# A change to a kernel

A Trainium2 kernel in raw Bass. Each change is traced through the code before it is run; then its result is given, and at the end why.

## The inputs

From the reference program:

~~~python
D_MODEL = 1024
BATCH = 1
SEQ = 512
DEPTH = 1
HEAD_DIM = 64
ATTN_HEADS = 8
ATTN_KV_HEADS = 2
ATTN_GROUP = ATTN_HEADS // ATTN_KV_HEADS
RET_HEADS = 8
ATTN_WIDTH = ATTN_HEADS * HEAD_DIM
KV_WIDTH = ATTN_KV_HEADS * HEAD_DIM
RET_WIDTH = RET_HEADS * HEAD_DIM
MIX_WIDTH = ATTN_WIDTH + RET_WIDTH
IN_PROJ = ATTN_WIDTH + 2 * KV_WIDTH + 4 * RET_WIDTH
WINDOW = 128
BLOCK = 128
RET_CHUNK = 128
ROPE_THETA = 10000.0
D_FF = -(-8 * D_MODEL // (3 * 256)) * 256
EPS = 1e-6
NEG_INF = -1e30
D_FF_2 = 2816
MLSTM_HEADS = 4
MLSTM_DQK = 128
MLSTM_DV = 256
MLSTM_CHUNK = 64
CONV_WIDTH = 4
FOX_HEADS = 16
FOX_DH = 64
FOX_BLOCK = 128
N_MOD = 9
MLSTM_QK = MLSTM_HEADS * MLSTM_DQK
MLSTM_V = MLSTM_HEADS * MLSTM_DV
FOX_W = FOX_HEADS * FOX_DH
MIX_SPLITS = (MLSTM_QK, MLSTM_QK, MLSTM_V, MLSTM_V, MLSTM_HEADS, MLSTM_HEADS, FOX_W, FOX_W, FOX_W, FOX_HEADS, D_MODEL, D_MODEL)
MIX_WIDTH_2 = 2 * MLSTM_QK + 2 * MLSTM_V + 2 * MLSTM_HEADS + 3 * FOX_W + FOX_HEADS + 2 * D_MODEL
def setup_inputs(seed=0):
    out = dict(first_inputs(seed))
    for name, value in second_inputs(seed + 1).items():
        if name != "x":
            out[name + "_2"] = value
    return out
def setup_inputs(seed=0):
    import zlib
    import numpy as np
    out = dict(_drawn_inputs(seed))
    spreads = {}
    factors = {'attn_norm_w': 2.814,
     'q_norm_w': 8.0,
     'k_norm_w': 8.0,
     'attn_sink': 8.0,
     'ret_norm_w': 6.735,
     'ffn_norm_w': 4.19,
     'b_ada_2': 4.579,
     'ffn1_norm_g_2': 8.0,
     'mix_norm_g_2': 8.0,
     'conv_b_2': 64.0,
     'mlstm_norm_g_2': 64.0,
     'fox_q_norm_g_2': 8.0,
     'fox_k_norm_g_2': 8.0,
     'ffn2_norm_g_2': 8.0,
     'conv_w_2': 8.0}
    for name, (base, spread) in spreads.items():
        noise = np.random.default_rng([zlib.crc32(name.encode()), seed]).standard_normal(out[name].shape)
        drawn = base * np.exp(spread * noise) if base else spread * noise
        out[name] = __import__('jax').numpy.asarray(drawn.astype(out[name].dtype))
    for name, factor in factors.items():
        out[name] = (out[name] * factor).astype(out[name].dtype)
    return out
~~~

## The kernel

This version passes the check below. Parts that the changes do not touch are left out, as marked.

~~~python
from contextlib import ExitStack
import numpy as np
import concourse.bass as bass
from concourse import mybir
F32 = mybir.dt.float32
F32R = mybir.dt.float32r
BF16 = mybir.dt.bfloat16
ALU = mybir.AluOpType
ACT = mybir.ActivationFunctionType
AX = mybir.AxisListType
P = 128
S = 512
D = 1024
KC = D // P
NB = S // P
DH = 64
FF = 2816
FC = FF // P
HALF = FC // 2
WC = KC * P
DC = HALF * P
EPS = 1e-6
NEG = -1e30
AH = 8
# ... lines 25 to 33 left out
N_ATT, N_RET, N_OUT, N_FF, N_DOWN = 6, 16, 8, 2 * FC, 16
N_MLSTM, N_FOX, N_MERGE = 6 * MH, 24, 32
SLAB = {}
# ... lines 37 to 41 left out
    SLAB[_name], TILE[_name] = _n, _q
# ... lines 43 to 57 left out
def build(nc, x_in, cols_in, const_in, rel_in, w_in, wd_in, ada_in, c_in, gates_in, out):
    ctx = ExitStack()
    with ctx:
        def sb(name, shape, dt=F32, scope=ctx):
            return scope.enter_context(nc.sbuf_tensor(name, shape, dt))
        sems = {}
        def sem(name):
            if name not in sems:
                sems[name] = ctx.enter_context(nc.semaphore(name))
            return sems[name]
        def primed(count):
            return count + 1
# ... lines 70 to 72 left out
        raw = sb("raw", [P, 2, DC])
        whi = sb("whi", [P, 2, DC], F32R)
        wlo = sb("wlo", [P, 2, DC], F32R)
# ... lines 76 to 79 left out
        ident = sb("ident", [P, P])
        ones = sb("ones", [P, P])
        blk = sb("blk", [P, P])
        identb = sb("identb", [P, P], BF16)
        ge = sb("ge", [P, P])
        geb = sb("geb", [P, P], BF16)
        leb = sb("leb", [P, P], BF16)
        ssum = sb("ssum", [P, S])
        sqn = sb("sqn", [P, 2, S])
        rstd = sb("rstd", [P, S])
        tmp = (sqn[:, 0, :], sqn[:, 1, :], ssum[:])
        gates_raw = sb("gates_raw", [P, KC * 96])
# ... lines 92 to 97 stand in the diff
        acth = sb("acth", [P, FC, S], F32R, ffs)
        actl = sb("actl", [P, FC, S], F32R, ffs)
        gsil = sb("gsil", [P, 2, S], F32, ffs)
        aprod = sb("aprod", [P, 2, S], F32, ffs)
        adaw = sb("adaw", [P, 2, D], F32, ffs)
        crow = sb("crow", [P, D], F32, ffs)
# ... lines 104 to 114 left out
        cos = sb("cos", [P, S], F32, abs_)
        sin = sb("sin", [P, S], F32, abs_)
        rot = sb("rot", [P, P], F32, abs_)
        leconst = sb("leconst", [P, P], F32, abs_)
        rraw = sb("rraw", [P, 2, S], F32, abs_)
        rsq = sb("rsq", [P, S], F32, abs_)
        rr = sb("rr", [P, S], F32, abs_)
        rt = sb("rt", [P, 2, S], F32, abs_)
# ... lines 123 to 129 left out
        vraw = sb("vraw", [P, S], F32, abs_)
        vtok = sb("vtok", [P, NB, P], F32, abs_)
        prob = sb("prob", [P, 2, S], F32, abs_)
        pT = sb("pT", [P, 2, S], F32, abs_)
# ... lines 134 to 196 left out
        bank = [ctx.enter_context(nc.psum_tensor(f"bank{i}", [P, S], F32)) for i in range(8)]
        proj = bank[0:2]
        def c1(name, i=0, rows=slice(0, P)):
            if isinstance(i, int):
                return col[rows, COL[name] + i:COL[name] + i + 1]
            return col[rows, bass.ds(i + COL[name], 1)]
        def chunk(t, m):
            flat = t[:].rearrange("p c s -> p (c s)") if len(t.shape) == 3 else t
            return flat[:, m * S:m * S + S] if isinstance(m, int) else flat[:, bass.ds(m * S, S)]
        BESIDE = (((0, 0, 7),), ((0, 7, 8), (1, 0, 3), 0, (1, 3, 5)), ((1, 5, 8), (2, 0, 2), 1, (2, 2, 3)), ((2, 3, 6), 2, (2, 6, 8)))
        RET_BESIDE = (((0, 0, 8),), ((1, 0, 6),), ((1, 6, 8), (2, 0, 4)), ((2, 4, 8),))
        QT = 1 + AH // 2
# ... lines 209 to 213 left out
            lo, hi = keys(k // 2)
            return (hi - lo + 1) * P
        FIRST = {1: "ff0", 2: "ff1", 3: "mlstm", 4: "ff2"}
        NORM = (1, 2, 4)
        def chunk_free(r, c):
# ... lines 219 to 224 stand in the diff
            for name in PRIMED:
                sp.sem_inc(sem(name), 1)
            def load(n, s, src, width):
                if not isinstance(n, int) or n >= 2:
                    sp.wait_ge(sem("w_lo"), primed(n - 1))
                sp.dma_start(raw[:, s, 0:width], src).then_inc(sem(f"raw_in{s}"), 16)
            def downs_before(n0):
                return sum(N_DOWN for d in ("down0", "down1", "down2") if SLAB[d] < n0)
            def load_wide(i, per, n0, k):
                n = n0 - downs_before(n0) + k
                src = w_in[n] if i is None else w_in[bass.ds(i * per + n, 1)].rearrange("a p n -> (a p) n")
                load(n0 + k if i is None else i * per + (n0 + k), (n0 + k) % 2, src, WC)
            def wide_loop(n0, pairs):
                with sp.Fori(0, pairs) as i:
                    for k in range(2):
                        load_wide(i, 2, n0, k)
            def load_down(run, i, k):
                load(i * 2 + (SLAB[f"down{run}"] + k), k % 2,
                     wd_in[bass.ds(i * 2 + (run * N_DOWN + k), 1)].rearrange("a p n -> (a p) n"), DC)
            def down_loop(run, first=0):
                with sp.Fori(0, N_DOWN // 2 - first) as i:
                    for k in range(2):
# ... lines 247 to 265 stand in the diff
                    sp.dma_start(crow[:], c_in).then_inc(sem("c_in"), 16)
                load_wide(None, 4, SLAB["ff0"], s)
            def load_ada(i, r0, s):
                sp.wait_ge(sem("ada_acc"), primed(i * 4 + (r0 + max(s - 1, 0))))
                sp.dma_start(adaw[:, s % 2, :], ada_in[bass.ds(i * 4 + (r0 + s), 1)].rearrange("a p n -> (a p) n")
                             ).then_inc(sem(f"ada_in{s % 2}"), 16)
            with sp.Fori(0, ADA0) as i:
                for s in range(4):
                    load_wide(i, 4, SLAB["ff0"] + 4, s)
                    load_ada(i, 0, s)
            wide_loop(SLAB["ff0"] + 4 * (ADA0 + 1), (N_FF - 4 * (ADA0 + 1)) // 2)
# ... lines 277 to 292 left out
            with sp.Fori(0, KC // 2) as i:
                for s in range(2):
                    sp.wait_ge(sem(f"evac{s}"), primed(i + (base + 1)))
                    sp.dma_start(out[:, bass.ds(i * (2 * S) + s * S, S)], chunk(h, i * 2 + s)).then_inc(sem("stored"), 16)
            sp.wait_ge(sem("stored"), 16 * KC)
        @block.gpsimd
        def _(pool):
            def low_loop(n0, count, width):
                with pool.Fori(0, count // 2) as i:
                    for s in range(2):
                        pool.wait_ge(sem("w_hi"), i * 2 + (n0 + s + 1))
                        nc.gpsimd.tensor_tensor(wlo[:, s, 0:width], raw[:, s, 0:width], whi[:, s, 0:width].bitcast(F32),
                                                ALU.subtract).then_inc(sem("w_lo"), 1)
            def after_norm(r):
                n = SLAB[FIRST[r]]
                if r == 3:
                    pool.wait_ge(sem("w_lo"), primed(n + 3))
                    pool.wait_ge(sem("w_hi"), n + 4)
                    nc.gpsimd.tensor_tensor(wlo[:, 1, 0:WC], raw[:, 1, 0:WC], whi[:, 1, 0:WC].bitcast(F32),
# ... lines 312 to 318 stand in the diff
            low_loop(SLAB["ff1"], 2, WC)
            after_norm(2)
            low_loop(SLAB["ff1"] + 4, N_FF - 4, WC)
            low_loop(SLAB["down1"], N_DOWN, DC)
            low_loop(SLAB["mlstm"], 2, WC)
            after_norm(3)
            low_loop(SLAB["mlstm"] + 4, SLAB["ff2"] + 2 - SLAB["mlstm"] - 4, WC)
            after_norm(4)
            low_loop(SLAB["ff2"] + 4, N_FF - 4, WC)
            low_loop(SLAB["down2"], N_DOWN, DC)
        @block.tensor
        def _(pe):
            def slab(n, s, b, uses, ih, il, chunks, first=True, last=True, ready=None, part=None):
                lo, hi = part or (0, len(chunks))
                if lo == 0:
                    pe.wait_ge(sem("w_lo"), primed(n + 1))
                if lo == 0 and first:
                    pe.wait_ge(sem(f"evac{b}"), primed(uses))
                for j in range(lo, hi):
                    k = chunks[j]
                    if ready:
                        pe.wait_ge(sem(ready[0]), primed(ready[1] + k + 1))
                    W = slice(j * P, j * P + P)
                    for a, (w, v) in enumerate(((whi, ih), (whi, il), (wlo, ih))):
                        mm = nc.tensor.matmul(proj[b][:], w[:, s, W], v[:, k, :], start=first and j == 0 and a == 0,
                                              stop=last and j == len(chunks) - 1 and a == 2, skip_group_check=True)
                if hi == len(chunks):
                    mm.then_inc(sem("mm_done"), 1)
# ... lines 347 to 358 stand in the diff
                    if j == 0:
                        pe.wait_ge(sem("z_lo"), primed(KC * r + k + 1))
                        if k == 2:
                            norm_sum(r)
                            if r > 1:
                                pe.wait_ge(sem("shifts"), r - 1)
                        if k == 4:
                            norm_sum_last(r)
                    if r > 1:
                        for a, w in enumerate((hi, lo)):
                            nc.tensor.matmul(bank[5][0:rows, at:at + 2], w(k), shs[:, r - 2, k, :], start=k == 0 and a == 0,
                                             stop=k == KC - 1 and a == 1, skip_group_check=True)
                    for a, (w, v) in enumerate(((hi, xh), (hi, xl), (lo, xh))):
                        mm = nc.tensor.matmul(dst, w(k), v[:, k, :], start=k == 0 and a == 0, stop=k == KC - 1 and a == 2,
                                              skip_group_check=True)
# ... lines 374 to 377 left out
            def unscaled_slab(r, s, dst, at, j):
                pe.wait_ge(sem("w_lo"), primed(SLAB[FIRST[r]] + s + 1))
                unscaled(r, lambda k: whi[:, s, k * P:(k + 1) * P], lambda k: wlo[:, s, k * P:(k + 1) * P], dst, at, j, "mm_done")
            def down(run):
                with pe.Fori(0, KC // 2) as i:
                    for s in range(2):
                        for f in range(2):
                            n = i * 4 + (SLAB[f"down{run}"] + 2 * s + f)
                            slab(n, f, s, i + (TILE[f"down{run}"] + s) // 2, acth, actl,
                                 range(f * HALF, f * HALF + HALF), first=f == 0, last=f == 1,
                                 ready=("act_lo", run * FC))
            def transpose_values(src, dst_bank, done):
                for b in range(NB):
                    tr = nc.tensor.transpose(dst_bank[:, b * P:(b + 1) * P], src[:, b * P:(b + 1) * P], ident[:])
# ... lines 392 to 400 stand in the diff
                W = window(2 * b)
                if b > 0:
                    pe.wait_ge(sem("probs"), t * 8 + 2 * b)
                elif t == 0:
                    pe.wait_ge(sem("rope_out"), primed(2))
# ... lines 406 to 408 left out
                for e in range(2):
                    H = slice(e * DH, e * DH + DH)
                    nc.tensor.matmul(bank[2 + e][:, 0:W], qall[H, t, b * P:(b + 1) * P], kf[H, C], start=True, stop=False, skip_group_check=True)
                for e in range(2):
                    dst = bank[2 + e]
# ... lines 414 to 417 left out
                    nc.tensor.matmul(dst[:, W:W + 1], ident[:], c1("sink", t + e * (AH // 2)), start=True, stop=True,
                                     skip_group_check=True).then_inc(sem("scores"), 1)
# ... lines 420 to 424 left out
                    pe.wait_ge(sem("rope_out"), primed(t * 2 + QT))
# ... lines 426 to 428 left out
            def win_values(t, b):
# ... lines 430 to 436 left out
                for j in range(hi - lo + 1):
                    for e in range(2):
                        H = slice(e * DH, e * DH + DH)
# ... lines 440 to 445 left out
                    pe.wait_ge(sem("rope_out"), primed(t * 2 + QT))
                else:
                    pe.wait_ge(sem("rope_part"), t * 4 + (2 * QT + 1))
                nc.tensor.matmul(bank[4][:], rot[:], rraw[:, j, :], start=True, stop=True).then_inc(sem("rope_rot"), 1)
            def ret_keys_turn(t):
                pe.wait_ge(sem("rope_out"), primed(t * 2 + (QT + 2)))
# ... lines 452 to 454 left out
            def ret_scores():
                for b in range(NB):
                    for e in range(2):
                        H, B = slice(e * DH, e * DH + DH), slice(b * P, (b + 1) * P)
# ... lines 459 to 461 left out
            def ret_states(t):
# ... lines 463 to 465 left out
                for e in range(2):
                    for b in range(NB):
                        mm = nc.tensor.matmul(kv[:, e, :, b], kz[:, b, e, :], rvtok[:, b, e * DH:e * DH + DH], start=True, stop=True,
                                              skip_group_check=True)
                mm.then_inc(sem("ret_kv"), 1)
            def ret_inner(t):
                pe.wait_ge(sem("ret_decayed"), t * 2 + 2)
                for b in range(NB):
                    for e in range(2):
                        H, B = slice(e * DH, e * DH + DH), slice(b * P, (b + 1) * P)
                        nc.tensor.matmul(bank[4][H, B], rvtok[:, b, H], prob[:, e, B], start=b == 0, stop=False, skip_group_check=True)
            def ret_cross(t):
# ... lines 478 to 480 left out
                for c in range(NB):
                    for e in range(2):
                        H, C = slice(e * DH, e * DH + DH), slice(c * P, (c + 1) * P)
                        at = 1 + e * NB * DH + c
# ... lines 485 to 491 left out
            def mixing_step(t, more=True):
                for b in range(NB):
# ... lines 494 to 506 left out
                    else:
                        for j, lo, hi in RET_BESIDE[b]:
                            wide("ret", t, 4, j, part=(lo, hi))
# ... lines 510 to 515 left out
                transpose_values(vraw, bank[4], "vT")
                wide("ret", t, 4, 3, part=(0, 5))
                ret_states(t)
                ret_inner(t)
                if more:
# ... lines 521 to 538 stand in the diff
            pe.wait_ge(sem("evac1"), primed(N_ATT // 2))
            transpose_values(vraw, bank[4], "vT")
            for t in range(AH // 2 - 1):
                mixing_step(t)
            mixing_step(AH // 2 - 1, more=False)
            for s, lo, hi in ((0, 0, 2), (0, 2, KC - 1), (1, 0, KC // 2), (0, KC - 1, KC), (1, KC // 2, KC)):
                if (s, lo) == (0, 2):
                    ret_sum(AH // 2 - 1)
                wide("out", 0, 2, s, ready=("y_lo", 0), ih=yh, il=yl, part=(lo, hi))
            with pe.Fori(0, N_OUT // 2 - 1) as i:
                for s in range(2):
                    wide("out", i, 2, s + 2, ih=yh, il=yl)
# ... lines 551 to 624 left out
            def fox_scores(t, tt, b):
# ... lines 626 to 630 left out
                for e in range(2):
                    H = slice(e * DH, e * DH + DH)
                    nc.tensor.matmul(bank[2 + e][:, 0:W], fq[H, tt, b * P:W], fk[H, tt, 0:W], start=True, stop=False,
                                     skip_group_check=True)
                for e in range(2):
                    H = slice(e * DH, e * DH + DH)
                    nc.tensor.matmul(bank[2 + e][:, 0:W], selp[H, tt, :], fsp[H, 0:W], start=False, stop=False,
                                     skip_group_check=True)
                for e in range(2):
                    nc.tensor.matmul(bank[2 + e][:, W - P:W], identb[:], leb[:], start=False, stop=True,
                                     skip_group_check=True).then_inc(sem("scores"), 1)
# ... lines 642 to 648 left out
            def fox_values(t, b):
# ... lines 650 to 653 left out
                for j in range(b + 1):
                    for e in range(2):
                        H = slice(e * DH, e * DH + DH)
# ... lines 657 to 715 left out
        def _(act):
            def split(i, per, n0, k, width):
                s = (n0 + k) % 2
                act.wait_ge(sem(f"raw_in{s}"), i * (8 * per) + ((n0 + k) // 2 * 16 + 16))
                if not isinstance(i, int) or i * per + n0 + k >= 2:
                    act.wait_ge(sem("mm_done"), i * per + (n0 + k - 1))
                nc.scalar.activation(whi[:, s, 0:width], raw[:, s, 0:width], ACT.Copy).then_inc(sem("w_hi"), 1)
# ... lines 723 to 736 left out
            def matmuls(n):
                act.wait_ge(sem("mm_done"), n)
            def square_chunk(r, m, k):
                if r > 0 or m > 1:
                    act.wait_ge(sem("ssum"), primed(m + ((KC - 1) * r - 1)))
                nc.scalar.activation(sqn[:, k, :], chunk(h, m), ACT.Square).then_inc(sem("sq"), 1)
            def inverse_root(name, i, src, dst, width):
                nc.scalar.activation(dst, src, ACT.Ln, scale=1.0 / width, bias=epsc[:]).then_inc(sem(name + "_ln"), 1)
                act.wait_ge(sem(name + "_ln"), i + 1)
                nc.scalar.activation(dst, dst, ACT.Exp, scale=-0.5).then_inc(sem(name + "_rstd"), 1)
            def z_high(r, m, weight):
                nc.scalar.activation(chunk(xh, m), chunk(h, m), ACT.Identity, scale=weight(m)).then_inc(sem("z_hi"), 1)
            def norm(r, shift=None, splits={}):
                act.wait_ge(sem("norm_sum"), primed(r + 1))
                inverse_root("norm", r, bank[6][:], rstd[:], D)
                for c in range(KC):
# ... lines 753 to 757 left out
                    if shift is None:
                        nc.scalar.activation(xh[:, c, :], tmp[c % 3], ACT.Copy).then_inc(sem("x_hi"), 1)
                        continue
                    sh = modc[:, shift * KC + c:shift * KC + c + 1]
                    nc.scalar.activation(xh[:, c, :], tmp[c % 3], ACT.Identity, bias=sh).then_inc(sem("x_hi"), 1)
            act.preload_act_table_set("natural_log_exp_and_others")
            act.wait_ge(sem("ones"), 1)
            def attn_weight(m):
                return c1("attn_norm", m)
            act.wait_ge(sem("cols_in"), 16)
            split(0, 2, 0, 0, WC)
            for c in range(KC):
# ... lines 770 to 792 stand in the diff
                if k >= 2:
                    act.wait_ge(sem("pT_ready"), t * 8 + (k - 1))
                st = stat[:, e, :]
                W = window(k) + 1
                nc.scalar.activation(prob[:, e, 0:W], bank[2 + e][:, 0:W], ACT.Exp, bias=st[:, 1:2],
                                     accum_out=st[:, 2:3]).then_inc(sem("probs"), 1)
            def win_copy(t, k):
# ... lines 800 to 802 left out
                nc.scalar.activation(pT[:, k % 2, 0:window(k)], bank[5 + k % 2][:, 0:window(k)],
                                     ACT.Copy).then_inc(sem("pT_copied"), 1)
            def ret_bands(t):
                act.wait_ge(sem("decay_log"), t * 4 + 4)
                nc.scalar.activation(band[:], band[:], ACT.Exp).then_inc(sem("decay"), 1)
            def ret_query_decays(t):
                for d in range(2):
                    at = (t * 2 + d) * P
                    nc.scalar.activation(xi[:, at:at + P], rel[:, (2 + d) * P:(3 + d) * P], ACT.Exp,
                                         scale=lgp[:, d * 4 + t:d * 4 + t + 1]).then_inc(sem("ret_consts"), 1)
            def ret_key_decays():
                for d in range(2):
                    H = slice(d * DH, d * DH + DH)
                    nc.scalar.activation(zeta[:, d * RH:(d + 1) * RH], lg[:, d * RH:(d + 1) * RH], ACT.Exp,
                                         scale=rel[:, 4 * P + d:4 * P + d + 1]).then_inc(sem("ret_consts"), 1)
# ... lines 818 to 821 left out
            def mixing_step(t, more=True, tail=True):
# ... lines 823 to 837 left out
                nc.scalar.activation(chunk(yh, t * 2), bank[7][:], ACT.Copy).then_inc(sem("y_hi"), 1)
                split(t, 4, n, 4, WC)
                act.wait_ge(sem("vT"), t + 2)
                nc.scalar.activation(rvtok[:].rearrange("p b n -> p (b n)"), bank[4][:], ACT.Copy).then_inc(sem("vtok"), 1)
                if more:
                    win_exps(t + 1, 0)
                    win_exps(t + 1, 1)
                act.preload_act_table(ACT.Silu)
                act.wait_ge(sem("evac1"), primed(t * 2 + (TILE["ret"] // 2 + 2)))
                nc.scalar.activation(rsil[:], rsil[:], ACT.Silu).then_inc(sem("ret_sil"), 1)
                split(t, 4, n, 5, WC)
                act.preload_act_table_set("natural_log_exp_and_others")
# ... lines 850 to 866 stand in the diff
            nc.scalar.activation(vtok[:].rearrange("p b n -> p (b n)"), bank[4][:], ACT.Copy).then_inc(sem("vtok"), 1)
            mixing_step(0, tail=False)
            with act.Fori(0, AH // 2 - 2) as i:
                mixing_step(i + 1)
            mixing_step(AH // 2 - 1, more=False)
            ret_roots(AH // 2 - 1)
            def square_added(r, name, i, s, weight):
                act.wait_ge(sem(f"evac{s}"), primed(i + ((TILE[name] + s) // 2 + 1)))
                square_chunk(r, i * 2 + s, s)
# ... lines 876 to 898 left out
                        act.wait_ge(sem("evac1"), primed(i * 2 + (TILE[f"ff{run}"] // 2 + 2 * i0 + jj + 1)))
# ... lines 900 to 918 left out
                act.wait_ge(sem("evac1"), primed(TILE[f"ff{run}"] // 2 + 2))
# ... lines 920 to 947 left out
            def conv_tile(hd, j, i, s):
                matmuls(i * 6 + (SLAB["mlstm"] + s + 1))
                act.wait_ge(sem("m_conv"), primed(hd * 2))
                nc.scalar.activation(qz[:, j, CONV - 1:], proj[j][:], ACT.Identity,
                                     bias=c1("b_mlstm", i * 6 + s)).then_inc(sem(f"evac{j}"), 1)
                split(i, 6, SLAB["mlstm"], s + 2, WC)
# ... lines 954 to 959 left out
            def mlstm_head(hd, more=True, first=False):
                n = SLAB["mlstm"]
                for j in range(2):
                    matmuls(hd * 6 + (n + j + 3))
                    act.wait_ge(sem("m_turned"), primed(hd * 2))
                    nc.scalar.activation(mvT[:, j, :], proj[j][:], ACT.Identity,
                                         bias=c1("b_mlstm", hd * 6 + (j + 2))).then_inc(sem(f"evac{j}"), 1)
# ... lines 967 to 980 left out
                nc.scalar.activation(so[:, 0, :], proj[0][:], ACT.Identity,
                                     bias=c1("b_mlstm", hd * 6 + 4)).then_inc(sem("evac0"), 1)
# ... lines 983 to 987 left out
                if first:
                    act.wait_ge(sem("m_cols"), 1)
                    cols = bank[6][:, 0:NB * 96].rearrange("p (b n) -> p b n", b=NB)
                    nc.scalar.activation(acol[:].rearrange("p (b n) -> p b n", b=NB), cols[:, :, 64:64 + MH],
                                         ACT.Copy).then_inc(sem("m_acols"), 1)
                    nc.scalar.activation(emmc[:].rearrange("p (n b) -> p b n", b=NB), cols[:, :, 32:32 + MH], ACT.Exp,
                                         scale=-1.0).then_inc(sem("m_acols"), 1)
                act.wait_ge(sem("m_bcast"), hd + 1)
                act.wait_ge(sem("m_nMd"), primed(hd))
                nc.scalar.activation(nM[:], bank[4][:], ACT.Copy).then_inc(sem("m_nM"), 1)
# ... lines 998 to 1002 left out
                nc.scalar.activation(so[:, 1, :], proj[1][:], ACT.Identity,
                                     bias=c1("b_mlstm", hd * 6 + 5)).then_inc(sem("evac1"), 1)
                split(hd, 6, n, 7, WC)
                mlstm_weight(hd, 2)
                mlstm_weight(hd, 3)
                act.preload_act_table(ACT.Sigmoid)
                act.wait_ge(sem("evac1"), primed(hd * 3 + (TILE["mlstm"] // 2 + 3)))
# ... lines 1010 to 1015 stand in the diff
                    spent = Dm[:, c // 2, c % 2 * DV:c % 2 * DV + DV]
                    nc.scalar.activation(spent, bank[4 + c][:, 0:DV], ACT.Square, scale=rden[:, c:c + 1],
# ... lines 1018 to 1027 stand in the diff
                    fox_tile(0, 0, 1, 1)
                for j in range(2):
                    act.wait_ge(sem("m_gated"), primed(hd * 2 + (j + 1)))
                    nc.scalar.activation(chunk(yah, hd * 2 + j), hn[:, j, :], ACT.Copy).then_inc(sem("m_yhi"), 1)
            def fox_tile(p, i, s, j, later=False):
                matmuls(i * 6 + (SLAB["fox"] + s + 1))
                act.wait_ge(sem("f_qk"), primed(p * 2))
                bias = c1("b_fox", i * 6 + s)
                nc.scalar.activation(fsq[:, j, :], proj[s % 2][:], ACT.Square, bias=bias)
                nc.scalar.activation(fraw[:, j, :], proj[s % 2][:], ACT.Identity, bias=bias).then_inc(sem(f"evac{s % 2}"), 1)
                if not later:
                    split(i, 6, SLAB["fox"], s + 2, WC)
# ... lines 1040 to 1058 left out
            def fox_values(i, s):
                matmuls(i * 6 + (SLAB["fox"] + s + 1))
                nc.scalar.activation(fvraw[:], proj[s % 2][:], ACT.Identity,
                                     bias=c1("b_fox", i * 6 + s)).then_inc(sem(f"evac{s % 2}"), 1)
# ... lines 1063 to 1067 left out
            def merge_tile(j):
                matmuls(SLAB["merge"] + j + 1)
                if j == 1:
                    nc.scalar.activation(br[:, 0, :], proj[1][:], ACT.Copy).then_inc(sem("evac1"), 1)
                else:
                    nc.scalar.activation(sg[:, j // 2, :], proj[0][:], ACT.Identity,
                                         bias=c1("b_merge", j // 2)).then_inc(sem("evac0"), 1)
# ... lines 1075 to 1119 left out
            def merge_step(i, ahead):
                n = SLAB["merge"] + 4
                for j in range(2):
                    matmuls(i * 4 + (n + 2 * j + 1))
                    act.wait_ge(sem("evac1"), primed(i * 2 + (TILE["merge"] // 2 + j + 1)))
                    nc.scalar.activation(sg[:, j, :], proj[0][:], ACT.Sigmoid,
                                         bias=c1("b_merge", i * 2 + (j + 2))).then_inc(sem("evac0"), 1)
# ... lines 1127 to 1143 left out
        def _(dve):
            V = nc.vector
            def matmuls(n):
                dve.wait_ge(sem("mm_done"), n)
            def add_square(r, m, k):
                dve.wait_ge(sem("sq"), m + (KC * r + 1))
                dve.wait_ge(sem("ssum"), primed(m + (KC - 1) * r))
                V.tensor_tensor(ssum[:], ssum[:], sqn[:, k, :], ALU.add).then_inc(sem("ssum"), 1)
# ... lines 1152 to 1158 stand in the diff
                                       ALU.subtract).then_inc(sem("z_lo"), 1)
            def norm(r, weight, shift=None, beside=None):
                def scaled(c):
                    if c >= 3:
                        dve.wait_ge(sem("x_lo"), primed(KC * (r - 1) + c - 2))
                    V.scalar_tensor_tensor(tmp[c % 3], chunk(h, c), weight(c), rstd[:], ALU.mult,
                                           ALU.mult).then_inc(sem("x_scaled"), 1)
                def low(c):
                    dve.wait_ge(sem("x_hi"), KC * (r - 1) + c + 1)
                    sh = 0.0 if shift is None else modc[:, shift * KC + c:shift * KC + c + 1]
                    V.scalar_tensor_tensor(xl[:, c, :], tmp[c % 3], sh, xh[:, c, :].bitcast(F32), ALU.add,
                                           ALU.subtract).then_inc(sem("x_lo"), 1)
                def weight_low(s):
                    n = SLAB[FIRST[r]] + 2 + s
                    dve.wait_ge(sem("w_lo"), primed(n))
                    dve.wait_ge(sem("w_hi"), n + 1)
                    V.tensor_tensor(wlo[:, s, 0:WC], raw[:, s, 0:WC], whi[:, s, 0:WC].bitcast(F32),
                                    ALU.subtract).then_inc(sem("w_lo"), 1)
                dve.wait_ge(sem("norm_rstd"), r + 1)
# ... lines 1178 to 1184 left out
                        beside()
                    if c == 5 and r == 3:
                        weight_low(0)
                    if c + 3 < KC:
                        scaled(c + 3)
# ... lines 1190 to 1220 stand in the diff
                    dve.wait_ge(sem("rope_out"), primed(p))
# ... lines 1222 to 1230 stand in the diff
                dve.wait_ge(sem("rope_rstd"), p + 1)
                V.tensor_tensor(dst, rt[:, 0, :], rr[:], ALU.mult).then_inc(sem("rope_out"), 1)
            def ret_rope(t, j, part):
                p = t * 2 + (QT + j)
                if part < 2:
                    rope_part(p, j, 4, part)
                else:
                    dve.wait_ge(sem("rope_part"), p * 2 + 2)
                    V.tensor_tensor((rqf, rkf)[j][:], rt[:, 0, :], rt[:, 1, :], ALU.add).then_inc(sem("rope_out"), 1)
            def ret_tile(t, j):
                matmuls(t * 4 + (SLAB["ret"] + j + 1))
                if j < 2:
                    V.scalar_tensor_tensor(rraw[:, j, :], proj[j][:], DH ** -0.5 if j else 1.0, rstd[:], ALU.mult,
                                           ALU.mult).then_inc(sem(f"evac{j}"), 1)
                else:
                    V.tensor_tensor((vraw, rsil)[j - 2][:], proj[j - 2][:], rstd[:], ALU.mult).then_inc(sem(f"evac{j - 2}"), 1)
            def ret_queries(t):
                dve.wait_ge(sem("rope_out"), primed(t * 2 + (QT + 1)))
                for e in range(2):
                    H = slice(e * DH, e * DH + DH)
                    for d in range(2):
                        at = xi[:, bass.ds(t * (2 * P) + d * P, P)][H].unsqueeze(1).to_broadcast([DH, NB - 1, P])
# ... lines 1253 to 1261 left out
            def ret_decayed(t, e):
                dve.wait_ge(sem("ret_scores"), t * 2 + (e + 1))
                D = band[:, e * P:(e + 1) * P].unsqueeze(1).to_broadcast([P, NB, P])
# ... lines 1265 to 1292 left out
            def ret_decay_logs(t):
# ... lines 1294 to 1297 left out
                for e in range(2):
                    at = slice(e * NB * DH, (e + 1) * NB * DH)
# ... lines 1300 to 1316 left out
            def mixing_step(t, more=True, tail=True):
# ... lines 1318 to 1345 left out
                V.tensor_tensor(chunk(yl, t * 2), bank[7][:], chunk(yh, t * 2).bitcast(F32), ALU.subtract).then_inc(sem("y_lo"), 1)
# ... lines 1347 to 1354 left out
            for e in range(2):
                H = slice(e * DH, e * DH + DH)
                V.tensor_copy(lgp[H, :].rearrange("p (d t) -> p d t", d=2), lg[H, :].rearrange("p (d t e) -> p d t e", d=2, e=2)[:, :, :, e]
                              ).then_inc(sem("lgp"), 1)
            for p in range(QT):
                if p == QT - 1:
                    win_maxima(0, 0)
# ... lines 1362 to 1368 stand in the diff
            V.memset(qx[0:DH, :, 0:P], 0.0).then_inc(sem("ret_pads"), 1)
            V.memset(qx[DH:P, :, S - P:S], 0.0).then_inc(sem("ret_pads"), 1)
            dve.wait_ge(sem("rel_in"), 16)
            dve.wait_ge(sem("ret_consts"), 12)
            mixing_step(0, tail=False)
            with dve.Fori(0, AH // 2 - 2) as i:
                mixing_step(i + 1)
            mixing_step(AH // 2 - 1, more=False)
# ... lines 1377 to 1382 left out
            def add_tile(name, per, r, gate, i, s, last=False):
                m = i * 2 + s
                matmuls(i * (2 * per) + (SLAB[name] + per * (s + 1)))
                V.scalar_tensor_tensor(chunk(h, m), proj[s][:], gate(m), chunk(h, m), ALU.mult,
                                       ALU.add).then_inc(sem(f"evac{s}"), 1)
# ... lines 1388 to 1406 left out
                V.tensor_tensor(aprod[:, jj, :], proj[1][:], gsil[:, jj, :], ALU.mult).then_inc(sem("evac1"), 1)
# ... lines 1408 to 1416 left out
                V.tensor_tensor(aprod[:, 0, :], bank[3][:], rstd[:], ALU.mult).then_inc(sem("evac1"), 1)
# ... lines 1418 to 1420 left out
                dve.wait_ge(sem("evac1"), primed(TILE[f"ff{run}"] // 2 + 1))
# ... lines 1422 to 1445 left out
            def modulations(r0, r1, v0, v1):
                at = slice(3 * r0 * KC, 3 * r1 * KC)
# ... lines 1448 to 1659 left out
                V.tensor_tensor(br[:, j, :], proj[1][:], sg[:, j, :], ALU.mult).then_inc(sem("evac1"), 1)
            def merged(m):
                dve.wait_ge(sem("evac1"), primed(m * 2 + (TILE["merge"] // 2 + 2)))
# ... lines 1663 to 1666 left out
            dve.wait_ge(sem("evac1"), primed(TILE["merge"] // 2 + 1))
# ... lines 1668 to 1680 left out
def constants():
    p = np.arange(P)
    ident = np.eye(P, dtype=np.float32)
    blk = (p[:, None] // DH == p[None, :] // DH).astype(np.float32)
    rot = np.zeros((P, P), np.float32)
# ... lines 1686 to 1690 left out
    ge = np.where(p[None, :] >= p[:, None], 0.0, NEG).astype(np.float32)
# ... lines 1692 to 1723 left out
    att = [tile(w_in, c) for c in (slice(kv0, kv0 + P), *pair, slice(kv0 + P, kv0 + 2 * P))]
# ... lines 1725 to 1747 left out
    for at, c in gate_rows:
# ... lines 1749 to 1778 left out
~~~

## The check

Each version is built for the chip and then run in the instruction-level simulator with its race detector on. The run must end, and the outputs must be finite and agree with the reference within bounds. A version can fail by a data race, a semaphore race, a deadlock, NaN or inf, wrong values, a read of memory that it has not written, or a refusal by the build. The simulator fills memory that was never written with NaN and refuses most reads of bytes that still belong to an earlier tile.

## Change 1, to the kernel above

~~~diff
--- before.py
+++ after.py
@@ -92,6 +92,7 @@
         stat = sb("stat", [P, 2, 8])
         lg = sb("lg", [P, 2 * RH])
         epsc = sb("epsc", [P, 1])
+        eps2 = sb("eps2", [P, 1])
         shs = sb("shs", [P, 3, KC, 2], F32R)
         fb = sb("fb", [P, 4])
         ffs = ExitStack()
@@ -219,6 +220,7 @@
             if c < KC - 1:
                 return "z_used", (r - 1) * (KC - 1) + c + 1
             return ("gates", 1) if r == 3 else ("mm_done", SLAB[FIRST[r]] + 2)
+        first_squares = (sqn[:, 0, :], rt[:, 0, :], rt[:, 1, :], prob[:, 0, :], prob[:, 1, :], pT[:, 0, :], pT[:, 1, :], sqn[:, 1, :])
         block = ctx.enter_context(nc.Block())
         @block.sync
         def _(sp):
@@ -247,19 +249,25 @@
                         load_down(run, i, 2 * first + k)
             def load_x(c):
                 sp.dma_start(h[:, c * 2 * S:(c + 1) * 2 * S], x_in[:, c * 2 * S:(c + 1) * 2 * S]).then_inc(sem(f"x_in{c}"), 16)
+            def load_const(dst, at, n, name):
+                sp.dma_start(dst[:], const_in[:, at:at + n]).then_inc(sem(name), 16)
             sp.dma_start(col[:], cols_in).then_inc(sem("cols_in"), 16)
             load_wide(None, 2, 0, 0)
-            load_x(0)
-            load_x(1)
+            for c in range(KC // 2):
+                load_x(c)
             load_wide(None, 2, 0, 1)
-            load_x(2)
-            load_x(3)
-            for dst, at, n in ((blk, P, P), (rot, 2 * P, P), (sin, 5 * P + S, S), (cos, 5 * P, S), (ident, 0, P), (ge, 3 * P, P),
-                               (leconst, 4 * P, P)):
-                sp.dma_start(dst[:], const_in[:, at:at + n]).then_inc(sem("const_in"), 16)
+            load_wide(None, 2, 2, 0)
+            load_const(blk, P, P, "turns_in")
+            load_const(rot, 2 * P, P, "turns_in")
+            load_const(sin, 5 * P + S, S, "angles_in")
+            load_const(cos, 5 * P, S, "angles_in")
+            load_const(ident, 0, P, "const_in")
+            load_const(ge, 3 * P, P, "const_in")
+            load_const(leconst, 4 * P, P, "const_in")
             sp.dma_start(rel[:], rel_in).then_inc(sem("rel_in"), 16)
+            load_wide(None, 2, 2, 1)
             sp.dma_start(gates_raw[:], gates_in).then_inc(sem("gates_in"), 16)
-            wide_loop(2, (SLAB["ff0"] - 2) // 2)
+            wide_loop(4, (SLAB["ff0"] - 4) // 2)
             for s in range(4):
                 if s == 2:
                     sp.wait_ge(sem("mm_done"), SLAB["ff0"])
@@ -312,7 +320,10 @@
                                             ALU.subtract).then_inc(sem("w_lo"), 1)
                 else:
                     pool.wait_ge(sem("w_lo"), primed(n + 4))
-            low_loop(0, SLAB["ff0"] + 2, WC)
+            pool.wait_ge(sem("w_hi"), 1)
+            nc.gpsimd.tensor_tensor(wlo[:, 0, 0:WC], raw[:, 0, 0:WC], whi[:, 0, 0:WC].bitcast(F32), ALU.subtract).then_inc(sem("w_lo"), 1)
+            pool.wait_ge(sem("w_lo"), primed(2))
+            low_loop(2, SLAB["ff0"], WC)
             after_norm(1)
             low_loop(SLAB["ff0"] + 4, N_FF - 4, WC)
             low_loop(SLAB["down0"], N_DOWN, DC)
@@ -347,12 +358,12 @@
             def wide(name, i, per, s, ready=None, ih=xh, il=xl, part=None):
                 slab(i * per + (SLAB[name] + s), s % 2, s % 2, i * (per // 2) + (TILE[name] + s) // 2, ih, il,
                      range(KC), ready=ready, part=part)
-            def norm_sum(r):
+            def norm_sum(r, at=6):
                 pe.wait_ge(sem("ssum"), primed((KC - 1) * (r + 1)))
-                nc.tensor.matmul(bank[6][:], ones[:], ssum[:], start=True, stop=False, skip_group_check=True)
-            def norm_sum_last(r):
+                nc.tensor.matmul(bank[at][:], ones[:], ssum[:], start=True, stop=False, skip_group_check=True)
+            def norm_sum_last(r, at=6):
                 pe.wait_ge(sem("sq"), KC * (r + 1))
-                nc.tensor.matmul(bank[6][:], ones[:], sqn[:, (KC - 1) % 2, :], start=False, stop=True,
+                nc.tensor.matmul(bank[at][:], ones[:], sqn[:, (KC - 1) % 2, :], start=False, stop=True,
                                  skip_group_check=True).then_inc(sem("norm_sum"), 1)
             def unscaled(r, hi, lo, dst, at, j, done, rows=P):
                 for k in range(KC):
@@ -392,9 +403,11 @@
                 tr.then_inc(sem(done), 1)
             pe.wait_ge(sem("ones"), 1)
             def sums_and_turn(p):
-                pe.wait_ge(sem("rope_raw"), p + 1)
-                pe.wait_ge(sem("rope_out"), primed(p))
-                nc.tensor.matmul(bank[5][:], blk[:], rsq[:], start=True, stop=True).then_inc(sem("rope_ss"), 1)
+                pe.wait_ge(sem(f"evac{p % 2}"), primed(p // 2 + 1))
+                pe.wait_ge(sem("rope_out"), primed(max(p - 1, 0)))
+                nc.tensor.matmul(bank[5 + p % 2 * 2][:], blk[:], rsq[:], start=True, stop=True).then_inc(sem("rope_ss"), 1)
+                if p > 0:
+                    pe.wait_ge(sem("rope_part"), p * 2 - 1)
                 nc.tensor.matmul(bank[6][:], rot[:], rraw[:, p % 2, :], start=True, stop=True).then_inc(sem("rope_rot"), 1)
             def win_scores(t, b):
                 lo, hi = keys(b)
@@ -521,18 +534,24 @@
                     win_scores(t + 1, 0)
                 wide("ret", t, 4, 3, part=(5, KC))
                 ret_cross(t)
+            for _ in range(20):
+                nc.tensor.matmul(bank[7][:, 0:P], ones[:], ones[:], start=True, stop=True)
             for p in range(N_ATT):
                 if p == 0:
-                    wide("att", 0, 2, 0, ready=("z_lo", 0), part=(0, KC - 1))
-                    norm_sum(0)
-                    norm_sum_last(0)
-                    wide("att", 0, 2, 0, ready=("z_lo", 0), part=(KC - 1, KC))
+                    wide("att", 0, 2, 0, ready=("z_lo", 0))
                     continue
-                wide("att", 0, 2, p, part=(0, KC // 2))
+                if p == 2:
+                    wide("att", 0, 2, p, part=(0, 2))
+                    norm_sum(0, at=4)
+                    norm_sum_last(0, at=4)
+                    wide("att", 0, 2, p, part=(2, KC // 2))
+                else:
+                    wide("att", 0, 2, p, part=(0, KC // 2))
                 if p == 1:
-                    pe.wait_ge(sem("const_ready"), 1)
+                    pe.wait_ge(sem("turns_in"), 32)
                 sums_and_turn(p - 1)
                 if p == N_ATT - 1:
+                    pe.wait_ge(sem("const_ready"), 1)
                     win_scores(0, 0)
                 wide("att", 0, 2, p, part=(KC // 2, KC))
             wide("ret", 0, 4, 0, part=(0, 4))
@@ -770,23 +789,25 @@
                 if c % 2 == 0:
                     act.wait_ge(sem(f"x_in{c // 2}"), 16)
                 z_high(0, c, attn_weight)
-                square_chunk(0, c, c % 2)
-                if c == 3:
-                    split(0, 2, 0, 1, WC)
-            act.wait_ge(sem("norm_sum"), primed(1))
-            inverse_root("norm", 0, bank[6][:], rstd[:], D)
+            split(0, 2, 0, 1, WC)
+            def first_square(c):
+                nc.scalar.activation(first_squares[c], chunk(h, c), ACT.Square).then_inc(sem("sq"), 1)
+            def first_norm():
+                act.wait_ge(sem("norm_sum"), primed(1))
+                nc.scalar.activation(ssum[:], bank[4][:], ACT.Copy).then_inc(sem("sumx"), 1)
+                inverse_root("norm", 0, bank[4][:], rstd[:], D)
             def rope_tile(p):
-                act.wait_ge(sem(f"evac{p % 2}"), primed(p // 2 + 1))
+                matmuls(p + 1)
                 act.wait_ge(sem("rope_out"), primed(max(p - 1, 0)))
-                nc.scalar.activation(rsq[:], pT[:, p % 2, :], ACT.Square)
-                nc.scalar.activation(rraw[:, p % 2, :], pT[:, p % 2, :], ACT.Identity,
-                                     scale=c1("q_norm" if p else "k_norm")).then_inc(sem("rope_raw"), 1)
+                nc.scalar.activation(rsq[:], proj[p % 2][:], ACT.Square)
+                nc.scalar.activation(rraw[:, p % 2, :], proj[p % 2][:], ACT.Identity,
+                                     scale=c1("q_norm" if p else "k_norm")).then_inc(sem(f"evac{p % 2}"), 1)
                 split(0, 2, 0, p + 2, WC)
             def rope_roots(p):
-                act.wait_ge(sem("rope_ss"), p + 1)
-                if p > 0:
-                    act.wait_ge(sem("rope_out"), primed(p))
-                inverse_root("rope", p, bank[5][:], rr[:], DH)
+                act.wait_ge(sem("rope_var"), p + 1)
+                nc.scalar.activation(rr[:], rr[:], ACT.Ln, scale=1.0 / DH, bias=eps2[:]).then_inc(sem("rope_ln"), 1)
+                act.wait_ge(sem("rope_ln"), p + 1)
+                nc.scalar.activation(rr[:], rr[:], ACT.Exp, scale=-0.5).then_inc(sem("rope_rstd"), 1)
             def win_exps(t, k):
                 e = k % 2
                 act.wait_ge(sem("negmax"), t * 8 + (k + 1))
@@ -850,17 +871,24 @@
                 act.wait_ge(sem("ret_values"), t + 1)
                 nc.scalar.activation(rsq[:], bank[4][:], ACT.Square).then_inc(sem("ret_sq"), 1)
             act.wait_ge(sem("q_scale"), 1)
-            for p in range(QT):
-                rope_tile(p)
+            first_square(0)
+            rope_tile(0)
+            for c in range(1, KC):
+                first_square(c)
+            rope_tile(1)
+            first_norm()
+            rope_roots(0)
+            for p in range(1, QT):
+                if p > 1:
+                    rope_tile(p)
                 if p == QT - 1:
                     win_exps(0, 0)
                 rope_roots(p)
-                if p == 0:
+                if p == 1:
                     act.wait_ge(sem("rel_in"), 16)
                     act.wait_ge(sem("lgp"), 2)
                     ret_key_decays()
-                else:
-                    ret_query_decays(p - 1)
+                ret_query_decays(p - 1)
             split(0, 2, 0, N_ATT + 1, WC)
             win_exps(0, 1)
             act.wait_ge(sem("vT"), 1)
@@ -1010,6 +1038,10 @@
                 for j in range(2):
                     nc.scalar.activation(so[:, j, :], so[:, j, :], ACT.Sigmoid).then_inc(sem("m_sig"), 1)
                 act.preload_act_table_set("natural_log_exp_and_others")
+                if more:
+                    conv_tile(hd + 1, 0, hd, 6)
+                else:
+                    fox_tile(0, 0, 0, 0)
                 act.wait_ge(sem("m_values"), primed(hd * NB + NB))
                 act.wait_ge(sem("m_rden"), hd + 1)
                 for c in range(NB):
@@ -1018,10 +1050,6 @@
                                          accum_out=hss[:, c:c + 1]).then_inc(sem("m_sq"), 1)
                 act.wait_ge(sem("m_sq"), hd * NB + NB)
                 inverse_root("m", hd, hss[:], hrs[:], DV)
-                if more:
-                    conv_tile(hd + 1, 0, hd, 6)
-                else:
-                    fox_tile(0, 0, 0, 0)
                 if more:
                     conv_tile(hd + 1, 1, hd, 7)
                 else:
@@ -1152,7 +1180,7 @@
             def clear_sum(r):
                 dve.wait_ge(sem("norm_sum"), primed(r))
                 V.memset(ssum[:], 0.0).then_inc(sem("ssum_clear"), 1)
-                dve.wait_ge(sem("ssum_clear"), r + 1)
+                dve.wait_ge(sem("ssum_clear"), r)
             def z_low(r, m, weight):
                 dve.wait_ge(sem("z_hi"), m + (KC * r + 1))
                 V.scalar_tensor_tensor(chunk(xl, m), chunk(h, m), weight(m), chunk(xh, m).bitcast(F32), ALU.mult,
@@ -1190,31 +1218,35 @@
                 if r != 3:
                     weight_low(1)
             V.memset(epsc[:], EPS)
+            V.memset(eps2[:], EPS * EPS)
             V.memset(ones[:], 1.0).then_inc(sem("ones"), 1)
-            clear_sum(0)
             dve.wait_ge(sem("cols_in"), 16)
-            for c in range(KC):
-                z_low(0, c, lambda m: c1("attn_norm", m))
-                if c < KC - 1:
-                    add_square(0, c, c % 2)
             V.tensor_scalar(lg[:], col[:, COL["decay_f"]:COL["decay_f"] + 2 * RH], -1.0, None, ALU.mult).then_inc(sem("lg"), 1)
             dve.wait_ge(sem("lg"), 1)
             V.tensor_tensor(lg[:], lg[:], col[:, COL["decay_f"]:COL["decay_f"] + 2 * RH], ALU.min).then_inc(sem("lg"), 1)
             V.tensor_scalar(c1("q_norm"), c1("q_norm"), DH ** -0.5, None, ALU.mult).then_inc(sem("q_scale"), 1)
             V.tensor_scalar(col[:, COL["fox_q"]:COL["fox_q"] + FH // 2], col[:, COL["fox_q"]:COL["fox_q"] + FH // 2], DH ** -0.5, None,
                             ALU.mult).then_inc(sem("q_scale"), 1)
-            def att_scaled(p):
-                matmuls(p + 1)
-                if p == 0:
-                    dve.wait_ge(sem("norm_rstd"), 1)
-                if p > 1:
-                    dve.wait_ge(sem("rope_raw"), p - 1)
-                V.tensor_tensor(pT[:, p % 2, :] if p < QT else vraw[:], proj[p % 2][:], rstd[:], ALU.mult).then_inc(sem(f"evac{p % 2}"), 1)
-            att_scaled(0)
-            dve.wait_ge(sem("const_in"), 16 * 7)
-            V.tensor_copy(identb[:], ident[:])
-            V.tensor_copy(geb[:], ge[:])
-            V.tensor_copy(leb[:], leconst[:]).then_inc(sem("const_ready"), 1)
+            for c in range(KC):
+                z_low(0, c, lambda m: c1("attn_norm", m))
+            dve.wait_ge(sem("w_lo"), primed(1))
+            dve.wait_ge(sem("w_hi"), 2)
+            V.tensor_tensor(wlo[:, 1, 0:WC], raw[:, 1, 0:WC], whi[:, 1, 0:WC].bitcast(F32), ALU.subtract).then_inc(sem("w_lo"), 1)
+            dve.wait_ge(sem("sq"), 2)
+            V.tensor_tensor(ssum[:], first_squares[0], first_squares[1], ALU.add).then_inc(sem("ssum"), 2)
+            for c in range(2, KC - 1):
+                dve.wait_ge(sem("sq"), c + 1)
+                dve.wait_ge(sem("ssum"), primed(c))
+                V.tensor_tensor(ssum[:], ssum[:], first_squares[c], ALU.add).then_inc(sem("ssum"), 1)
+            def local_values():
+                matmuls(N_ATT)
+                dve.wait_ge(sem("norm_rstd"), 1)
+                V.tensor_tensor(vraw[:], proj[1][:], rstd[:], ALU.mult).then_inc(sem("evac1"), 1)
+            def const_casts():
+                dve.wait_ge(sem("const_in"), 16 * 3)
+                V.tensor_copy(identb[:], ident[:])
+                V.tensor_copy(geb[:], ge[:])
+                V.tensor_copy(leb[:], leconst[:]).then_inc(sem("const_ready"), 1)
             def rope_part(p, slot, turned, part):
                 if part == 0:
                     dve.wait_ge(sem("rope_rot"), p + 1)
@@ -1222,9 +1254,17 @@
                     V.tensor_tensor(rt[:, 0, :], bank[turned][:], sin[:], ALU.mult).then_inc(sem("rope_part"), 1)
                 else:
                     V.tensor_tensor(rt[:, 1, :], rraw[:, slot, :], cos[:], ALU.mult).then_inc(sem("rope_part"), 1)
+            def rope_var(p):
+                dve.wait_ge(sem("rope_ss"), p + 1)
+                dve.wait_ge(sem("sumx"), 1)
+                V.scalar_tensor_tensor(rr[:], ssum[:], DH * EPS / D, bank[5 + p % 2 * 2][:], ALU.mult,
+                                       ALU.add).then_inc(sem("rope_var"), 1)
             def normed_rope(p, dst):
+                if p == 0:
+                    dve.wait_ge(sem("angles_in"), 32)
                 for part in range(2):
                     rope_part(p, p % 2, 6, part)
+                rope_var(p)
                 dve.wait_ge(sem("rope_part"), p * 2 + 2)
                 V.tensor_tensor(rt[:, 0, :], rt[:, 0, :], rt[:, 1, :], ALU.add).then_inc(sem("rope_sum"), 1)
                 dve.wait_ge(sem("rope_sum"), p + 1)
@@ -1362,7 +1402,10 @@
                     win_maxima(0, 1)
                     win_scale(0, 0)
                 normed_rope(p, qall[:, p - 1, :] if p else kf[:])
-                att_scaled(p + 1)
+                if p == 0:
+                    const_casts()
+                if p == QT - 1:
+                    local_values()
                 if p == QT - 1:
                     win_scale(0, 1)
             V.memset(rst[:], 0.0).then_inc(sem("ret_pads"), 1)
~~~

### Trace

1. The diff in order.
- `eps2`, [P,1] F32, is new.
- `first_squares` lists eight [P,S] views: `sqn` halves, `rt`, `prob`, `pT`.
- sync: x loads move before slab 1, consts split into `turns_in`, `angles_in`, `const_in`, and slabs 2 and 3 are hoisted.
- pool: slab 0's low part stays, slab 1's leaves, and `low_loop(2, SLAB["ff0"], WC)` follows.
- PE: `norm_sum` gains `at`; `sums_and_turn` uses banks 5/7 and waits `evac`; 20 warm-up matmuls write bank 7; the norm sums go to bank 4 during tile 2.
- ACT: squares come after the z highs; `first_norm`, new `rope_tile`, new `rope_roots`, new order; `conv_tile(hd+1,0)` or `fox_tile(0,0,0,0)` moves up.
- DVE: `clear_sum` waits for r; slab 1's low part, `rope_var`, `const_casts`, `local_values` are added.

2. sync slabs. Load n>=2 waits `w_lo >= primed(n-1)` = n. Slab 2 into slot 0 waits 2, slab 3 waits 3. Can `w_lo >= 2` be met before slab 0 is spent? `w_lo` is primed to 1; slab 0 gives 2, slab 1 gives 3. Slab 1's DVE subtract waits `primed(1)` = 2, so order is fixed. Slab 2's load behind `w_lo>=2` sits ahead of the turns and const loads; slab 0's low part needs only slab 0, `w_hi` 1. Slab 3 waits `w_lo` 3, given by DVE after `z_low` 0..7, which needs x and cols, both issued earlier. No cycle.

3. `raw_in` counts. Split(0,2,0,k) waits `k//2*16+16`. Slab 2 on `raw_in0` waits 32, and its load waits `w_lo` 2, after split 0 consumed the first 16. `wide_loop(4, (ff0-4)//2)` covers 4..ff0-1, ff0 = 22 being even. Every slab once.

4. pool. `low_loop(2, ff0)`: count ff0 covers slabs 2..ff0+1, matching the old end. It first waits `w_hi >= 3`, and `primed(2)` = 3 has been seen on `w_lo`, so increments stay ordered. Is the DVE's slab 1 read of `whi[:,1]` covered? `w_hi >= 2`, given by `split(0,2,0,1)`. Split 3 overwrites `whi[:,1]` after `mm_done >= 2`, and slab 1's matmuls wait `w_lo >= primed(2)` = 3. Closed.

5. Squares. ACT after cols: split 0, z highs 0..7, split 1, then `q_scale`, square 0, `rope_tile(0)`, squares 1..7, `rope_tile(1)`, `first_norm`. `rope_tile(0)` waits `mm_done` 1 and `primed(0)` = 1 on `rope_out`, and its last act is split 2, which waits `raw_in0` 32 and `mm_done` 1. `rope_tile(1)` waits `mm_done` 2 and `rope_out >= 1`. Split 3 needs `raw_in1` 32: slab 3's load is queued behind const loads with no waits. Good.

6. Buffer reuse: `rsq` has one copy. `rope_tile(1)` writes `rsq` after `rope_out >= primed(0)` = 1, which the primer already gives. The PE reads `rsq` for p=0 in `sums_and_turn(0)`, during tile 1, before tile 1's second half. `mm_done` 2 comes from tile 1's last matmul, after that read in PE order, and matmuls complete in program order. For p=2, `mm_done` 3 follows `sums_and_turn(1)`. So does every tile. `sums_and_turn(p)` waits `evac{p%2} >= primed(p//2+1)` : p=0 gives 2, fed by `rope_tile(0)`. The square has no increment of its own; the following Identity increments, on ACT's strict FIFO. The old code had the same shape with `rope_raw`, and the Trainium skill says a same-engine read after write can be stale, yet here the consumer is PE and the increment comes from a later ACT instruction of equal size; the previous kernel had the identical unincremented square before `rope_raw`, and `fox_tile` also does it, so the check orders in-order completions.

7. `rraw` slot. `rope_tile(p)` overwrites slot p%2 last read by tile p-2: PE rot matmul and DVE `rope_part` 1. Wait `rope_out >= primed(p-1)` = p covers tiles 0..p-2. Closed.

8. Banks 5 and 7. `sums_and_turn(p)` writes bank 5 or 7, last read by `rope_var(p-2)`; wait `rope_out >= primed(p-1)` covers tile p-2's output. Bank 6 was read by `rope_part(p-1)` part 0, whose increment is number 2(p-1)+1 = 2p-1: exactly the wait. Before: p=4, waits 7. Warm-up in bank 7 reads `ones`, guarded by the `ones` wait; same-engine writes in order. `win_scores(0,0)` uses bank 2. Bank 7's later readers and writers are in mixing, where bank 7 is written by window values after p=4's (bank 5) and p=3's (bank 7) reads; window values wait on pT copies following `rope_out`. Closed.

9. Bank 4 for the norm. PE writes it in tile 2. ACT reads it for `sumx` and Ln. Next writer on PE is the `vraw` transposition, which needs `evac1` from `local_values`, behind `norm_rstd`, so after Ln. Closed; the ret tile's rot use of bank 4 follows later.

10. `norm_sum` waits `ssum >= primed(7)` = 8. DVE increments: 2, then c=2..6 gives five, total 7, plus primer = 8. c=2 waits `primed(2)` = 3: primer 1 + 2 = 3, met. c=6 waits 7: 3+4 = 7. Is an increment of 2 legal on a compute semaphore? The language says compute semaphores can increment by 1. The old primer and loads use other counts; ACT and DVE completion increments larger than one are not forbidden in printed material, though the Key Constraints phrase reads "compute semaphores by 1". That remains a risk.
The last square, index 7, is in `sqn[:,1,:]`; `norm_sum_last` reads `sqn[:, 7%2]` = slot 1, matching. It waits `sq >= 8`. `sq` counts eight.

11. Does `ssum` get overwritten in time? ACT's `sumx` copy writes `ssum` after `norm_sum` 2, after PE read it. DVE adds are ordered through PE. `rope_var(p)` waits `sumx`. The next `clear_sum(1)` waits `norm_sum >= 2`, then memsets; `ssum_clear` now waits r: first clear is r=1, value 1. Correct, since `clear_sum(0)` is gone. The memset follows `rope_var` reads on DVE by program order and many waits.

12. Scratch reuse. `rt[:,0]` and `rt[:,1]` hold squares 1 and 2. DVE's `rope_part(0)` overwrites after its own reads, which DVE's waits on `ssum` in the later adds cover; c=2's read is covered by c=3's wait `primed(3)`. `prob` and `pT` (3..6): ACT `win_exps` writes `prob` much later, behind `negmax`. `pT[:,0..1]` are squares 5, 6, later written by `win_copy`. `sqn[:,0]` and `[:,1]`: next written in `square_added` later. `rt` scope is `abs_`, defined before `first_squares`. Does `abs_` alias `ffs`? Those are used later or earlier as before; `adaw`/`crow` loads wait `mm_done` ff0. Unchanged.

13. RMS algebra. The new tile is unscaled: raw q u, true q = u·r, r² = 1/(S/D+EPS). Per head rsqrt(r²·sum(u²)/DH + EPS) times r = rsqrt(sum(u²)/DH + EPS·(S/D+EPS)). With `rr = ssum·DH·EPS/D + sum`, scale 1/DH gives sum/DH + EPS·S/D, plus bias EPS². Exact. EPS² = 1e-12 is an fp32 normal. `ret` tiles still scale by `rstd`. `sumx` holds the broadcast sum over D, right for every partition.

14. `rope_roots(0)` in order: ACT waits `rope_var` 1; DVE `normed_rope(0)` needs `angles_in` 32, `rope_rot` 1, `rope_ss` 1, `sumx` 1. PE: tile 1 first half, `turns_in`, sums 0, tile 1 rest, tile 2 parts (0,2): this needs `w_lo >= primed(3)` = 4, needing split 2 (done in `rope_tile(0)`) and `evac0 >= primed(1)`, given by `rope_tile(0)`. Then norm sums. ACT reaches `first_norm` after split 3, needing `mm_done` 2. No cycle. `rr` writes: `rope_var(1)` by DVE comes after `rope_part(1,…)` part 0's wait `rope_out >= primed(1)`, which covers the `rope_out` mult of p=0 and its read of `rr`. ACT's Exp p finishes before `rope_rstd`. 
Tile 3 on PE waits `evac1 >= primed(1)` and `sums_and_turn(2)` waits `evac0 >= 3` from `rope_tile(2)`, which ACT issues after `rope_roots(0)`; its `rope_out >= primed(1)` = 2 follows from root 0. `sums_and_turn(2)` waits `rope_part >= 3`, from p=1: DVE `rope_part(1,…)` waits `rope_rot` 2. Good.

15. End of QT. Tile 5: PE waits `const_ready`, given after `normed_rope(0)`. `win_scores(0,0)` waits `rope_out >= primed(2)` = 3. `sums_and_turn(4)` comes before. DVE p=4 does `win_maxima(0,0)` before `normed_rope(4)`: PE reaches the scores after sums 4, which wait `rope_out >= primed(3)`, available. ACT: `rope_tile(4)`, then `win_exps(0,0)`, then roots 4. `negmax` precedes. `local_values` writes `evac1` for tile 5: counts on `evac1` are tiles 1,3 by ACT, then DVE; ordered by `mm_done` 6, since tile 5 waited `evac1 >= primed(2)`. `vraw` is then read with `primed(3)`. Tile 4's `evac0` similarly.

16. The mLSTM move: `conv_tile` (hd+1, 0) waits `mm_done >= hd*6+mlstm+7`, that is slab hd*6+mlstm+6, and `m_conv >= primed(2(hd+1))`, before ACT computes `m_sq` and `hrs`. Does PE reach slab 6 without ACT's norm result? Previously the tile came right after `inverse_root`; `m_values` by PE is produced either before or after that slab, neither needing ACT's square. DVE's `m_conv` increments come from conv work, before the head norm. `evac0` then fires before `m_sq`. For the fox side `f_qk >= primed(0)` is primed. `conv_tile` includes split slot s+2 = 8, gated by `mm_done`. The PE and DVE orders there are left out, so it cannot be closed fully, but `qz` reuse is guarded by `m_conv`.

17. Weighing. `q_norm` scale: `rope_tile` for p>0 reads `c1("q_norm")` after `q_scale`; kept. The `lg` lines now precede `z_low`. `lgp` still follows. The riskiest accesses are `ssum` as sum holder, closed by `sumx`, and the two-square seeding with increment 2, whose legality rests on the builder. The forecast is a pass, with residual doubt on the moved mLSTM tile and that increment.

Verdict before the run: it passes the check (chance of passing: 73 in 100).

### Result

The version passed the check. It also gave the right result on a Trainium2 chip.

## Why change 1 passed

A near version deadlocked:

~~~text
DeadlockException: Deadlock detected!
simulate(): machine quiescent with 7 timeline(s) still parked — deadlock:
  Core 0: ACT waits for DVE, DVE waits for ACT.
  The program has branches, so an instruction said to be still to come may never run.
  Core 0: ACT is stuck at I-5176 (Activation, kernel.py:794): q_scale (Sem190) is 0 and must be >= 1. DVE I-7399 (TensorScalarPtr, kernel.py:1238) would add 1, but comes 14 instructions after I-7379, where DVE is stuck; 1 more instruction would add to it.
[cut]
~~~

From that version to this one:

~~~diff
--- before.py
+++ after.py
@@ -1222,4 +1222,10 @@
             V.memset(ones[:], 1.0).then_inc(sem("ones"), 1)
             dve.wait_ge(sem("cols_in"), 16)
+            V.tensor_scalar(lg[:], col[:, COL["decay_f"]:COL["decay_f"] + 2 * RH], -1.0, None, ALU.mult).then_inc(sem("lg"), 1)
+            dve.wait_ge(sem("lg"), 1)
+            V.tensor_tensor(lg[:], lg[:], col[:, COL["decay_f"]:COL["decay_f"] + 2 * RH], ALU.min).then_inc(sem("lg"), 1)
+            V.tensor_scalar(c1("q_norm"), c1("q_norm"), DH ** -0.5, None, ALU.mult).then_inc(sem("q_scale"), 1)
+            V.tensor_scalar(col[:, COL["fox_q"]:COL["fox_q"] + FH // 2], col[:, COL["fox_q"]:COL["fox_q"] + FH // 2], DH ** -0.5, None,
+                            ALU.mult).then_inc(sem("q_scale"), 1)
             for c in range(KC):
                 z_low(0, c, lambda m: c1("attn_norm", m))
@@ -1233,10 +1239,4 @@
                 dve.wait_ge(sem("ssum"), primed(c))
                 V.tensor_tensor(ssum[:], ssum[:], first_squares[c], ALU.add).then_inc(sem("ssum"), 1)
-            V.tensor_scalar(lg[:], col[:, COL["decay_f"]:COL["decay_f"] + 2 * RH], -1.0, None, ALU.mult).then_inc(sem("lg"), 1)
-            dve.wait_ge(sem("lg"), 1)
-            V.tensor_tensor(lg[:], lg[:], col[:, COL["decay_f"]:COL["decay_f"] + 2 * RH], ALU.min).then_inc(sem("lg"), 1)
-            V.tensor_scalar(c1("q_norm"), c1("q_norm"), DH ** -0.5, None, ALU.mult).then_inc(sem("q_scale"), 1)
-            V.tensor_scalar(col[:, COL["fox_q"]:COL["fox_q"] + FH // 2], col[:, COL["fox_q"]:COL["fox_q"] + FH // 2], DH ** -0.5, None,
-                            ALU.mult).then_inc(sem("q_scale"), 1)
             def local_values():
                 matmuls(N_ATT)
~~~

The easiest place to break is the start-up handshake between ACT and DVE. The change moves all eight squares behind ACT's `act.wait_ge(sem("q_scale"), 1)`; in the kernel before, `square_chunk(0, c, c % 2)` ran ahead of that wait. DVE now adds them only after `dve.wait_ge(sem("sq"), 2)`, up to c = 6, which waits for 7. So the first `q_scale` increment must precede the first `sq` wait on DVE's queue. It does: `V.tensor_scalar(c1("q_norm"), ...).then_inc(sem("q_scale"), 1)` stands before the `z_low` loop and needs only `cols_in` and earlier DVE work.

The near version had those lines after the adds. Its message says ACT is stuck with `q_scale` at 0, and that DVE's I-7399, which would raise it, comes 14 instructions after I-7379, where DVE is stuck. The cut message does not name DVE's semaphore; it is likely `sq`, since `first_square(0)` is behind ACT's wait. The "1 more instruction" fits the `fox_q` scale. The two versions differ only in where these lines stand.

The kernel before also had them after the squares, harmlessly: there `add_square` needed squares that ACT issued before its `q_scale` wait. The rule comes from the code and the message: each engine's queue is in order, so an increment behind a wait that depends on it never happens.

The trace in hindsight. The forecast was right, but the trace did not test the risk that the near run shows. Step 5 lists "`q_scale`, square 0" without asking where DVE issues the increment, and step 17 says only "kept".
- Step 3, "ff0 = 22": likely 30, as `N_ATT`, `N_RET` and `N_OUT` give 6 + 16 + 8; the table is left out, and both values are even.
- Step 8, "uses bank 2": `bank[2 + e]` is banks 2 and 3.
- Step 10, "The old primer and loads use other counts": the primer is `sp.sem_inc(sem(name), 1)`; the loads use 16.

The result settles the doubt about `then_inc(sem("ssum"), 2)` and the moved mLSTM tile. Step 16, and the window values in step 8, rested on left-out lines.

To carry over. When a change moves one engine's producing work behind a wait, check that the other engine issues the increment for that wait before its own first wait on that work.
